# A change to a kernel

A Trainium2 kernel in raw Bass. Each change is traced through the code before it is run; then its result is given, and at the end why.

## The inputs

From the reference program:

~~~python
D_MODEL = 2048
BATCH = 1
SEQ = 256
DEPTH = 2
HEAD_DIM = 128
ROPE_THETA = 10000.0
NORM_EPS = 1e-6
A_HEADS = 8
A_WIDTH = A_HEADS * HEAD_DIM
DIL_CONFIGS = ((128, 1), (512, 4), (2048, 16))
B_HEADS = 4
B_VDIM = 2 * HEAD_DIM
B_WIDTH = B_HEADS * B_VDIM
Q_BLOCK = 128
C_HEADS = D_MODEL // HEAD_DIM
C_WIDTH = C_HEADS * HEAD_DIM
MOBA_BLOCK = 256
MOBA_TOPK = 3
MOBA_Q_CHUNK = 16
AB_IN = 3 * A_WIDTH + 3 * B_WIDTH + (A_WIDTH + B_WIDTH)
C_IN = 4 * C_WIDTH
N_AB = (DEPTH + 1) // 2
N_C = DEPTH // 2
DEPTH_2 = 1
GRID_W = 64
CTX_LEN = 256
EPS = 1e-6
D_SGU = D_MODEL // 4
SGU_HEADS = 4
SGU_HD = D_SGU // SGU_HEADS
SGU_CHUNK = 128
D_MLSTM = D_MODEL // 2
MLSTM_HEADS = 4
MLSTM_HD = D_MLSTM // MLSTM_HEADS
MLSTM_CHUNK = 128
QK_CONV = 3
D_POOL = D_MODEL // 4
POOL_WINDOWS = (2, 4, 8, 16)
POOL_GC = D_POOL // len(POOL_WINDOWS)
N_GATES = 2 * 2 * MLSTM_HEADS
OFF_U = 0
OFF_V = OFF_U + D_SGU
OFF_P = OFF_V + D_SGU
OFF_Q = OFF_P + D_POOL
OFF_O = OFF_Q + D_MLSTM
def setup_inputs(seed=0):
    out = dict(first_inputs(seed))
    for name, value in second_inputs(seed + 1).items():
        if name != "x":
            out[name + "_2"] = value
    return out
def setup_inputs(seed=0):
    import zlib
    import numpy as np
    out = dict(_drawn_inputs(seed))
    spreads = {}
    factors = {'norm_ab': 3.896,
     'subln_ab': 7.206,
     'norm_c': 8.0,
     'final_norm': 2.671,
     'ctx_2': 4.337,
     'c_ctx_2': 4.682,
     'ada_b_2': 2.958,
     'norm_mix_2': 4.111,
     'norm_ffn_2': 19.4,
     'sgu_norm_2': 8.0,
     'sgu_b_2': 4.645,
     'mlstm_norm_2': 41.325,
     'pool_scale_2': 3.379,
     'qk_conv_2': 3.021}
    for name, (base, spread) in spreads.items():
        noise = np.random.default_rng([zlib.crc32(name.encode()), seed]).standard_normal(out[name].shape)
        drawn = base * np.exp(spread * noise) if base else spread * noise
        out[name] = __import__('jax').numpy.asarray(drawn.astype(out[name].dtype))
    for name, factor in factors.items():
        out[name] = (out[name] * factor).astype(out[name].dtype)
    return out
~~~

## The kernel

This version passes the check below. Parts that the changes do not touch are left out, as marked.

~~~python
import math
from contextlib import ExitStack
import numpy as np
import concourse.bass as bass
from concourse import mybir
F32, F32R, BF16 = mybir.dt.float32, mybir.dt.float32r, mybir.dt.bfloat16
I32, U32 = mybir.dt.int32, mybir.dt.uint32
ALU, ACT, AX = mybir.AluOpType, mybir.ActivationFunctionType, mybir.AxisListType
P = 128
S = 256
T = S // P
D = 2048
# ... lines 13 to 18 left out
Q = K // KC
# ... lines 20 to 22 left out
GRID_W, WINDOWS = 64, (2, 4, 8, 16)
MH, MD = 4, 256
U_AT, V_AT, PL_AT, Q_AT, O_AT, K_AT, VM_AT, G_AT = 0, 512, 1024, 1536, 2560, 3584, 4608, 5632
PH, PK, NK = 8, 16, 128
# ... lines 27 to 49 left out
def window_tables():
    rows, cols = S // GRID_W, GRID_W
# ... lines 52 to 61 left out
def kernel_body(nc, A, out):
    ctx = ExitStack()
    with ctx:
# ... lines 65 to 67 left out
        XT_AT = X_AT + 16384
        RAW_AT = XT_AT + 32768
        WS_AT = RAW_AT + 32768
# ... lines 71 to 80 left out
        def sem(name):
            return ctx.enter_context(nc.semaphore(name))
# ... lines 83 to 134 left out
        order_neg = const("order_neg_sb", [P, 2, P])
# ... lines 136 to 138 left out
        m_from = const("m_from", [MH, 2, 2])
        m_to = const("m_to", [MH, 2, 2])
        decay_x = const("decay_x", [MH, 4, MH])
        col = const("col", [P, 64])
# ... lines 143 to 149 left out
        q_t = at("q_t", [P, 8, S], XT_AT)
        k_t = at("k_t", [P, 8, S], XT_AT + 8192)
        rows_of = [{n: at(f"row_c_{n}", [MH, 2, S], RAW_AT + 16384 + i * 2048) for i, n in enumerate(("i", "f", "b", "m", "a_true", "nm_true", "wk", "wp"))}]
        rows_of[0]["th"] = at("row_c_th", [MH, 2, S], rot_at)
        rows = {n: at(f"row_{n}", [MH, 2, S], XT_AT + 16384 + i * 2048) for i, n in enumerate(("i", "f", "b", "m", "a_true", "nm_true", "wk", "wp"))}
# ... lines 155 to 158 left out
        from_state = [at(f"from_state{i}", [P, MD + 1], WS_AT + 10368 + i * 1056) for i in range(2)]
        num = [at(f"num{i}", [P, MD + 1], WS_AT + 12480 + i * 1056) for i in range(2)]
        e_arg = [at(f"e_arg{i}", [P, P], WS_AT + 14592 + i * 512) for i in range(2)]
        p_t = [at(f"p_t{i}", [P, P], WS_AT + 15616 + i * 512) for i in range(2)]
        conv = [at(f"conv{i}", [P, S], WS_AT + 8256 + i * 1024) for i in range(2)]
        def state(d, hh, b):
            o = 5632 + (hh * 2 + b) * (MD + 1)
            return h[:, d, o:o + MD + 1]
# ... lines 167 to 229 left out
        bank = ctx.enter_context(nc.psum_tensor("bank", [P, 8, 512], F32))
        x_landed = [sem(f"x_landed{i}") for i in range(4)]
        eye_landed, c_landed, const_landed, aux_landed = (sem(n) for n in ("eye_landed", "c_landed", "const_landed", "aux_landed"))
        w_landed = [sem(f"w_landed{i}") for i in range(RAW)]
        out_stored = sem("out_stored")
        passed, passed_pool = sem("passed"), sem("passed_pool")
        raw_used = sem("raw_used")
        hi_ready = sem("hi_ready")
        chunk_multiplied = sem("chunk_multiplied")
        ada_landed = [sem(f"ada_landed{i}") for i in range(2)]
        ada_used = sem("ada_used")
        evacuated = sem("evacuated")
        norm_step, act_step = sem("norm_step"), sem("act_step")
        blocks_turned, hi_written, lo_written = sem("blocks_turned"), sem("hi_written"), sem("lo_written")
        second_ready = sem("second_ready")
        roped, qk_turned, qk_copied, scored, shifted = sem("roped"), sem("qk_turned"), sem("qk_copied"), sem("scored"), sem("shifted")
        exped, weighed, p_turned, p_copied, mixed, mix_taken = (sem(n) for n in ("exped", "weighed", "p_turned", "p_copied", "mixed", "mix_taken"))
        names = """silu_done acc_summed row_taken gates_multiplied ml_a ml_row ml_exp conv_turned convolved conv_silu conv_scaled
# ... lines 248 to 259 stand in the diff
        block = ctx.enter_context(nc.Block())
        plan = {}
        chunks = tiles = 0
        for name, n in (("ab_in", 16), ("ab_out", 4), ("c_in", 16), ("c_out", 4)):
            plan[name] = dict(n=n, c0=chunks, t0=tiles)
            chunks += n * Q
            tiles += n
        weights = {"ab_in": A["w_in_ab"][0], "ab_out": A["w_out_ab"][0], "c_in": A["w_in_c"][0], "c_out": A["w_out_c"][0]}
        for name, n, first in (("ctx", 4, K_AT), ("lat", 11, 0), ("mix_out", 4, 0), ("wq", 4, 0)):
            plan[name] = dict(n=n, c0=chunks, t0=tiles, **{"from": first})
            chunks += n * Q
            tiles += n + n % 2
        weights.update(ctx=A["w_in_2"][0], lat=A["w_in_2"][0], mix_out=A["w_out_2"][0], wq=A["peer_wq_2"][0])
# ... lines 273 to 300 left out
        def gemm_act(act, g, take=False):
            def tile(n, s, before=take):
                for kk in range(K):
# ... lines 304 to 309 left out
                    act.activation(w_hi[:, kk % WS, :], raw[:, q % RAW, kk % KC, :], ACT.Copy).then_inc(hi_ready, 1)
# ... lines 311 to 330 left out
        def gemm_dve(dve, g, take=None):
# ... lines 332 to 334 left out
            def step(n, s, before=True):
# ... lines 336 to 437 left out
        def split_hi_act(act, g, s):
# ... lines 439 to 442 left out
            act.activation(w_hi[:, s % WS, :], raw[:, q % RAW, s % KC, :], ACT.Copy).then_inc(hi_ready, 1)
# ... lines 444 to 494 left out
        def modulate(dve, i, v, k, to, last=True):
# ... lines 496 to 533 left out
        def layer_sp(sp, L):
# ... lines 535 to 546 left out
            first = Q // 2 if L["name"] == "ab" else 0
            for i in range(4 * Q):
                n, kk = out_slot(KC * i)
                sp.wait_ge(raw_used, KC * (g["c0"] + i + 1))
                sp.dma_start(raw[:, i % RAW, :, :], w[(kk // KC + first) % Q][:, :, n * N:(n + 1) * N]).then_inc(w_landed[i % RAW], 16)
        def layer_act(act, L):
            g = L["into"]
            for s in range(256):
# ... lines 555 to 559 left out
                if L["name"] == "ab" and s == 2:
                    act.wait_ge(rows_cleared, 1)
                    act.dma_start(acc[2][0:1, :], A["ada_b_rows"][:, 0, :]).then_inc(bias_row_landed, 16)
# ... lines 563 to 578 left out
        def take_tile_act(act, L, n):
# ... lines 580 to 582 left out
            for t in range(T):
                last = act.activation(h[:, t, at_:at_ + N], bank[:, 2 * (n % 2) + t, :], ACT.Silu if n % 4 == 0 else ACT.Copy,
                                      scale=small[:, 6 + t:7 + t])
            last.then_inc(evacuated, 1)
        def layer_pe(pe, L):
# ... lines 588 to 602 left out
            for s in range(64):
# ... lines 604 to 616 left out
                if n == 0 and kk % 2 == 0:
                    pe.wait_ge(y_low, L["p0"] + kk // 2 + 1)
                multiply_pe(pe, g, s, n, kk, y_block)
        def layer_dve(dve, L):
# ... lines 621 to 650 left out
            if not ab:
                dve.drain().then_inc(row_summed, 1)
            g = L["out"]
            for s in range(64):
# ... lines 655 to 662 left out
                if not ab:
                    if s in (16, 28):
                        sum_cols_dve(dve, (s - 16) // 12, 1)
                    if s == 28:
# ... lines 667 to 669 left out
                        last.then_inc(mod_ready, 1)
                    ctx_norm_dve(dve, s)
                split_lo_dve(dve, g, s)
                if ab and s == 6:
                    dve.wait_ge(bias_row_landed, 16)
# ... lines 675 to 927 left out
        def last_cols_pe(pe, i):
# ... lines 929 to 934 left out
            if i == K - 1:
                last.then_inc(acc_summed, 1)
        def last_cols_dve(dve):
            dve.wait_ge(acc_summed, 5)
# ... lines 939 to 942 left out
        def sum_row_pe(pe, i):
            pe.wait_ge(bias_row_landed, 16 * (i - 1))
            pe.wait_ge(row_summed, i - 1)
            for c in range(4):
                last = pe.matmul(bank[:, 4 + c, :], ones[:, :], acc[i][:, c * 512:(c + 1) * 512], start=True, stop=True)
            last.then_inc(row_multiplied, 1)
        def take_row_act(act, i):
            act.wait_ge(row_multiplied, i + 1)
            act.activation(m_row[i][:, :].rearrange("p (c n) -> p c n", c=4), bank[:, 4:8, :], ACT.Copy).then_inc(row_taken, 1)
# ... lines 952 to 960 left out
        def block_high_act(act, v, g, scale, shift, high):
# ... lines 962 to 964 left out
            for j in range(4):
                k = g % GQ * 4 + j
                act.activation(xg[:, g % 2, j * P:(j + 1) * P], bank[:, 4 + g % 4, j * P:(j + 1) * P], ACT.Identity,
                               scale=scale[:, k:k + 1], bias=shift[:, k:k + 1])
            act.drain()
            act.activation(group(high, g), xg[:, g % 2, :].rearrange("p (k n) -> p k n", k=4), ACT.Copy).then_inc(hi_written, 1)
# ... lines 971 to 988 left out
        def normalise_one_act(act, u, t, src, to):
            act.wait_ge(norm_step, PRE + 3 * u + 3)
            act.activation(to[:, t, :], src[:, t, :], ACT.Copy, scale=small[:, 6 + t:7 + t]).then_inc(second_ready, 1)
        def ctx_norm_act(act, s):
# ... lines 993 to 1005 left out
            if s == 34:
                act.wait_ge(mod_ready, 1)
# ... lines 1008 to 1040 left out
        def ctx_gemm_act(act):
            g = plan["ctx"]
            for s in range(4 * K):
# ... lines 1044 to 1054 left out
                if s == 15:
                    act.wait_ge(x_scaled, 1)
# ... lines 1057 to 1061 left out
                if s == 28:
                    act.activation(wg_parts[:, :, 0:16], wg[:, :, :], ACT.Copy).then_inc(wg_ready, 1)
# ... lines 1064 to 1071 left out
        def ctx_gemm_dve(dve):
            g = plan["ctx"]
            for s in range(4 * K):
# ... lines 1075 to 1082 left out
                if s in (8, 10):
                    t = (s - 8) // 2
                    done = dve.scalar_tensor_tensor(x[:, t, :], x[:, t, :], small[:, 6 + t:7 + t], row_w[:, :], ALU.mult, ALU.mult)
                    if t:
                        done.then_inc(x_scaled, 1)
# ... lines 1088 to 1096 left out
                if s == 30:
                    dve.wait_ge(wg_ready, 1)
                    dve.tensor_tensor(wg_parts[:, :, 16:32], wg[:, :, :], wg_parts[:, :, 0:16].bitcast(F32), ALU.subtract).then_inc(wg_ready, 1)
# ... lines 1100 to 1109 left out
        def lat_gemm_pe(pe):
            g = plan["lat"]
            for s in range(11 * K):
# ... lines 1113 to 1121 left out
                if s == 9:
                    pe.wait_ge(gates_added, 1)
# ... lines 1124 to 1134 left out
        def lat_gemm_act(act):
            g = plan["lat"]
            for s in range(11 * K):
# ... lines 1138 to 1159 left out
                if s == 104:
                    act.wait_ge(rows_cleared, 2)
                    act.dma_start(acc[3][0:1, :], A["ada_b_rows"][:, 1, :]).then_inc(bias_row_landed, 16)
                    act.dma_start(sgu_g[:, :], A["sgu_norm_2"].partition_broadcast(P)).then_inc(sgu_landed, 16)
# ... lines 1164 to 1182 left out
        def lat_gemm_dve(dve):
            g = plan["lat"]
            scans = ml_rows_dve(dve, 0)
            for s in range(11 * K):
# ... lines 1187 to 1197 left out
                if s == 67:
                    dve.wait_ge(ml_a, 2)
                    dve.tensor_copy(col[:, 0:16], bank[:, 4, 0:16])
                    dve.tensor_copy(col[:, 48:64], bank[:, 4, 48:64]).then_inc(coefs_taken, 1)
                    dve.memset(acc[1][:, :], 0.0)
                if s == 68:
                    dve.memset(acc[3][:, :], 0.0).then_inc(rows_cleared, 1)
# ... lines 1205 to 1209 left out
                if s == 173:
# ... lines 1211 to 1213 left out
                    dve.wait_ge(sgu_landed, 16)
# ... lines 1215 to 1218 left out
                for i in range(28):
                    if s == 72 + i * 11 // 3:
                        if i == 24:
                            dve.wait_ge(bias_row_landed, 32)
# ... lines 1223 to 1231 left out
        def ctx_gates_pe(pe, i):
            if i == 0:
                pe.wait_ge(wg_ready, 2)
            gate_blocks_pe(pe, range(8 * i, 8 * i + 8), lambda kk: (xc_hi[:, kk, :], xc_lo[:, kk, :]))
        def gates_act(act, u):
            act.wait_ge(gates_multiplied, u + 1)
            act.activation(gates_raw[:, :], bank[0:32, 4, 0:S], ACT.Copy).then_inc(gates_copied, 1)
        def gates_turn_pe(pe, u):
            pe.wait_ge(gates_copied, u + 1)
            for t in range(T):
                last = pe.matmul(bank[:, 5, t * 16:(t + 1) * 16], gates_raw[:, t * P:(t + 1) * P], both_parts[:, :], start=True, stop=True)
            last.then_inc(gates_turned, 1)
        def ctx_conv_pe(pe, i):
            if i == 0:
                pe.wait_ge(evacuated, PRE + plan["lat"]["t0"])
                pe.wait_ge(ml_row, 1)
# ... lines 1248 to 1252 left out
        def ctx_conv_act(act, i):
# ... lines 1254 to 1257 left out
            act.activation(conv_c[i % 2][:, :], bank[:, 4 + i % 4, 0:S], ACT.Copy, scale=conv_w[:, 8 + i, 1:2]).then_inc(conv_scaled, 1)
# ... lines 1259 to 1264 left out
        def ctx_conv_silu_act(act, i):
            act.wait_ge(convolved, i + 1)
            act.activation(k_tc[:, i, :], conv_c[i % 2][:, :], ACT.Silu).then_inc(conv_silu, 1)
        def ctx_cols_pe(pe, g):
            t, half = g // 2, g % 2
            pe.wait_ge(conv_silu, 8)
            for j in range(4):
                last = pe.transpose(bank[:, 4 + g, j * P:(j + 1) * P], k_tc[:, half * 4 + j, t * P:(t + 1) * P], eye[:, :])
            last.then_inc(k_turned, 1)
        def ctx_cols_act(act, g):
            t, half = g // 2, g % 2
            act.wait_ge(k_turned, g + 1)
            act.activation(h[:, t, CTX_K + half * N:CTX_K + (half + 1) * N], bank[:, 4 + g, :], ACT.Copy, scale=MD ** -0.5).then_inc(cols_taken, 1)
        def ctx_coefs_pe(pe):
            pe.wait_ge(ml_exp, 3)
            pe.wait_ge(decays_spread, 1)
            pe.wait_ge(cols_taken, 1)
# ... lines 1282 to 1285 left out
            pe.matmul(bank[:, 4, 48:64], ones[0:MH, :], decay_x[:, :, :].rearrange("h c n -> h (c n)"), start=True, stop=True).then_inc(ml_a, 1)
        def ctx_unit(j):
            return units(j // 8)[j % 8]
        def ctx_weigh_act(act, j):
            d, t, hh = ctx_unit(j)
            if j == 0:
                act.wait_ge(coefs_taken, 1)
# ... lines 1293 to 1296 left out
            act.activation(v_weighed_c[j % 2][:, MD:MD + 1], coef(0, d, t, hh), ACT.Copy).then_inc(upd_weighed, 1)
        def ctx_update_pe(pe, j):
            d, t, hh = ctx_unit(j)
            pe.wait_ge(cols_taken, 4)
            pe.wait_ge(coefs_taken, 1)
# ... lines 1302 to 1308 left out
        def ctx_update_dve(dve, j):
            d, t, hh = ctx_unit(j)
            dve.wait_ge(upd_multiplied, j + 1)
            ci = j // 8
# ... lines 1313 to 1317 left out
        def gates_dve(dve, u):
            dve.wait_ge(gates_turned, u + 1)
            dve.tensor_tensor(gates[:, :, :], bank[:, 5, 0:32].rearrange("p (t g) -> p t g", t=T), wide(gate_b[:, :].unsqueeze(1), [P, T, 16]),
                              ALU.add).then_inc(gates_added, 1)
# ... lines 1322 to 1332 left out
        def ml_rows_dve(dve, u):
            rows, r_, chunk = row_views(u)
# ... lines 1335 to 1339 left out
            dve.drain().then_inc(ml_row, 1)
            yield
            dve.wait_ge(ml_exp, 3 * u + 1)
            dve.tensor_scalar(r_("b"), r_("b"), 1.0, None, ALU.add)
            dve.drain().then_inc(ml_row, 1)
            yield
            dve.wait_ge(ml_exp, 3 * u + 2)
# ... lines 1347 to 1355 left out
            for ci in range(2):
                o = slice(ci * P, (ci + 1) * P)
                dve.drain()
                dve.tensor_copy(m_from[:, :, ci], m_now[:, :])
                dve.drain()
                for d in range(2):
                    dve.tensor_tensor_scan(rows["m"][:, d, o], ones[0:MH, :], rows["i"][:, d, o], m_now[:, d:d + 1], ALU.mult, ALU.max)
                yield
                dve.drain()
                dve.tensor_copy(m_to[:, :, ci], rows["m"][:, :, ci * P + P - 1])
                dve.drain()
                dve.tensor_tensor(m_now[:, :], rows["b"][:, :, ci * P + P - 1], m_to[:, :, ci], ALU.add)
                yield
            dve.drain()
            dve.tensor_tensor(r_("th"), r_("b"), r_("m"), ALU.add)
            dve.drain()
            dve.tensor_tensor(chunk("f"), chunk("i"), wide(m_to[:, :, :].unsqueeze(3), [MH, 2, 2, P]), ALU.subtract)
            yield
            dve.tensor_tensor(chunk("b"), wide(m_from[:, :, :].unsqueeze(3), [MH, 2, 2, P]), chunk("m"), ALU.subtract)
            dve.drain()
            dve.tensor_tensor(m_from[:, :, :], m_from[:, :, :], m_to[:, :, :], ALU.subtract)
            yield
            for d in range(2):
                step = -1 if d else 1
                dve.tensor_copy(rows["a_true"][:, d, :], rows["i"][:, d, ::step])
                dve.tensor_scalar(rows["nm_true"][:, d, :], rows["m"][:, d, ::step], -1.0, None, ALU.mult)
            dve.drain().then_inc(ml_row, 1)
            yield
            dve.wait_ge(ml_exp, 3 * u + 3)
            dve.tensor_tensor(decay_x[:, :, :], wide(m_from[:, :, :].rearrange("h d c -> h (d c)").unsqueeze(2), [MH, 4, MH]),
                              wide(eye[0:MH, 0:MH].unsqueeze(1), [MH, 4, MH]), ALU.mult).then_inc(decays_spread, 1)
            yield
        def ml_rows_act(act, u, part):
            rows, r_, _ = row_views(u)
            act.wait_ge(ml_row, 3 * u + part + 1)
            if part == 0:
                act.activation(r_("b"), r_("b"), ACT.Exp, scale=-1.0).then_inc(ml_exp, 1)
# ... lines 1393 to 1407 stand in the diff
        def conv_pe(pe):
            pe.wait_ge(ml_row, 4)
            for i, (at_, _, _, _) in enumerate(conv_blocks()):
                if i >= 4:
                    pe.wait_ge(convolved, C0 + i - 3)
                for t in range(T):
                    last = pe.transpose(bank[:, 4 + i % 4, t * P:(t + 1) * P], h[:, t, at_:at_ + P], eye[:, :])
                last.then_inc(conv_turned, 1)
                last_cols_pe(pe, i)
                if i == 4:
# ... lines 1418 to 1423 stand in the diff
            dve.wait_ge(conv_scaled, C0 + i + 1)
            dve.scalar_tensor_tensor(dst[:, 1:S], src[:, 0:S - 1], conv_w[:, b, 0:1], dst[:, 1:S], ALU.mult, ALU.add)
            dve.drain()
# ... lines 1427 to 1432 stand in the diff
                    act.drain()
                    act.wait_ge(conv_turned, C0 + i + 1)
                    act.activation(conv[i % 2][:, :], bank[:, 4 + i % 4, 0:S], ACT.Copy, scale=conv_w[:, b, 1:2]).then_inc(conv_scaled, 1)
                if i:
                    _, target, j, _ = blocks[i - 1]
                    act.wait_ge(convolved, C0 + i)
# ... lines 1439 to 1446 stand in the diff
        def keys_cols_pe(pe, g):
            t, half = g // 2, g % 2
            if g == 0:
                pe.wait_ge(conv_silu, C0 + 8)
            if g == 1:
                pe.wait_ge(pool_taken, 1)
            if g == 3:
                pe.wait_ge(cols_taken, 5)
            for j in range(4):
                last = pe.transpose(bank[:, KEY_BANK[g], j * P:(j + 1) * P], k_t[:, half * 4 + j, t * P:(t + 1) * P], eye[:, :])
            last.then_inc(k_turned, 1)
        def keys_cols_act(act, g):
            t, half = g // 2, g % 2
            act.wait_ge(k_turned, 4 + g + 1)
            act.activation(h[:, t, K_AT + half * 512:K_AT + half * 512 + 512], bank[:, KEY_BANK[g], :], ACT.Copy, scale=MD ** -0.5).then_inc(cols_taken, 1)
        def ml_cols_pe(pe):
            pe.wait_ge(ml_exp, 6)
            for q, n in enumerate(("wk", "wp", "i")):
                for d in range(2):
                    for t in range(T):
                        o = 64 + q * 16 + d * 8 + t * 4
                        pe.matmul(bank[:, 0, o:o + 4], rows[n][:, d, t * P:(t + 1) * P], eye[0:MH, 0:MH], start=True, stop=True)
            pe.wait_ge(decays_spread, 2)
# ... lines 1470 to 1483 stand in the diff
            for _ in range(2):
                next(steps)
            gate_u_dve(dve)
            for _ in range(2):
                next(steps)
            for i in range(16):
                if i < 6:
                    next(steps)
                if i == 6:
                    v_one_dve(dve)
# ... lines 1494 to 1505 stand in the diff
            gates_act(act, 1)
            act.dma_start(pool_w[:, :, :], A["pool_w_2"]).then_inc(aux_landed, 16)
            act.dma_start(pool_g[:, :], A["pool_scale_2"].partition_broadcast(P)).then_inc(aux_landed, 16)
            ml_rows_act(act, 1, 0)
            ml_rows_act(act, 1, 1)
            conv_act(act)
            act.wait_ge(acc_summed, 5)
            act.dma_start(mlstm_g[:, :], A["mlstm_norm_2"].partition_broadcast(P)).then_inc(mlstm_g_landed, 16)
            act.wait_ge(coefs_taken, 2)
        def ml_start_pe(pe):
            gate_blocks_pe(pe, range(K), lambda kk: (xt_hi[:, kk, :], xt_lo[:, kk, :]))
            gates_turn_pe(pe, 1)
            pe.wait_ge(gates_added, 2)
            ml_rows_pe(pe)
# ... lines 1520 to 1527 stand in the diff
            dve.wait_ge(mix_multiplied, 2)
            for t in range(T):
                dve.tensor_copy(v_one[:, t, :, 0:MD], h[:, t, VM_AT:VM_AT + 1024].rearrange("p (h d) -> p h d", h=MH))
                dve.memset(v_one[:, t, :, MD:MD + 1], 1.0)
        def units(ci):
            return [(d, 1 - ci if d else ci, hh) for d in range(2) for hh in range(MH)]
        def coef(q, d, t, hh):
            return col[:, q * 16 + d * 8 + t * 4 + hh:q * 16 + d * 8 + t * 4 + hh + 1]
        def update_act(act, w0, ci):
            for j, (d, t, hh) in enumerate(units(ci)):
                if j >= 2:
                    act.wait_ge(upd_multiplied, w0 + j - 1)
                act.activation(v_weighed[j % 2][:, :], v_one[:, t, hh, :], ACT.Copy, scale=coef(0, d, t, hh)).then_inc(upd_weighed, 1)
        UPDATE_BANK = (0, 4, 6)
        def update_pe(pe, w0, ci):
            for j, (d, t, hh) in enumerate(units(ci)):
# ... lines 1544 to 1546 left out
                for b in range(2):
                    o = K_AT + hh * MD + b * P
                    last = pe.matmul(bank[:, UPDATE_BANK[j % 3] + b, 0:MD + 1], h[:, t, o:o + P], v_weighed[j % 2][:, :], start=True, stop=True)
                last.then_inc(upd_multiplied, 1)
        def update_dve(dve, w0, ci):
            for j, (d, t, hh) in enumerate(units(ci)):
                dve.wait_ge(upd_multiplied, w0 + j + 1)
                decay = col[:, 48 + (d * 2 + ci) * 4 + hh:49 + (d * 2 + ci) * 4 + hh]
                for b in range(2):
                    st = state(d, hh, b)
                    last = dve.scalar_tensor_tensor(st, st, decay, bank[:, UPDATE_BANK[j % 3] + b, 0:MD + 1], ALU.mult, ALU.add)
                last.then_inc(upd_taken, 1)
# ... lines 1559 to 1598 stand in the diff
                        mix_high_act(act, 1)
                    d, t, hh = us[j - 2]
                    act.wait_ge(ml_taken, u0 + j - 1)
                    if j >= 4:
                        act.drain()
                    last = act.activation(square_y[j % 2][:, :], h[:, t, Q_AT + hh * MD:Q_AT + (hh + 1) * MD], ACT.Square,
                                          accum_out=small[:, 40 + 4 * t + hh:41 + 4 * t + hh])
            if ci:
                last.then_inc(out_square, 1)
        def unit_dve(dve, ci):
            us = units(ci)
            u0 = 8 * ci
# ... lines 1611 to 1616 stand in the diff
                den = n_[:, MD:MD + 1]
                floor = small[:, 10 + j % 2:11 + j % 2]
                dve.tensor_scalar(floor, den, coef(2, d, t, hh), None, ALU.max)
                dve.drain()
                dve.scalar_tensor_tensor(den, den, -1.0, floor, ALU.mult, ALU.max)
                dve.drain()
                dve.reciprocal(small[:, 8 + j % 2:9 + j % 2], den)
                dve.drain()
                o = h[:, t, Q_AT + hh * MD:Q_AT + (hh + 1) * MD]
                r = small[:, 8 + j % 2:9 + j % 2]
                if ci == 0:
                    last = dve.tensor_scalar(o, n_[:, 0:MD], r, None, ALU.mult)
# ... lines 1629 to 1651 stand in the diff
            pe.wait_ge(evacuated, PRE + plan["lat"]["t0"] + 12)
            pe.wait_ge(sgu_w_landed, 16)
            pe.wait_ge(mix_ready, 1)
            for t in range(T):
                for g in range(4):
                    last = pe.matmul(bank[:, t, g * P:(g + 1) * P], sgu_w[:, g, :], h[:, t, V_AT + g * P:V_AT + (g + 1) * P], start=True, stop=True)
            last.then_inc(mix_multiplied, 1)
        def windows_pe(pe):
            pe.wait_ge(windows_landed, 16)
# ... lines 1661 to 1671 left out
        def pooled_act(act):
            act.wait_ge(mix_multiplied, 2)
            for g in range(4):
                last = act.activation(pooled[g][:, :], pool_sums(g), ACT.Copy)
            last.then_inc(mix_scaled, 1)
        def gate_u_dve(dve):
# ... lines 1678 to 1682 left out
            last.then_inc(u_gated, 1)
        def pool_out_dve(dve):
# ... lines 1685 to 1687 left out
            last.then_inc(pool_taken, 1)
# ... lines 1689 to 1691 left out
        def mix_turn_pe(pe, p):
            g = TURNS[p]
            if p == 2:
                pe.wait_ge(ml_scaled, 16)
            if p == 4:
                pe.wait_ge(ml_taken, 16)
            if p >= 4:
                pe.wait_ge(lo_written, PRE + NG * 4 + p - 3)
                pe.wait_ge(y_ready, 2 * (p - 3))
# ... lines 1701 to 1704 left out
        def mix_high_act(act, p):
            act.wait_ge(blocks_turned, PRE + NG * 4 + p + 1)
            act.activation(group(xt_hi, TURNS[p]), bank[:, TURN_BANK[p], :].rearrange("p (k n) -> p k n", k=4), ACT.Copy).then_inc(hi_written, 1)
# ... lines 1708 to 1724 left out
        def mix_gemm_dve(dve):
# ... lines 1726 to 1729 left out
            dve.tensor_scalar(small[:, 16:24], small[:, 40:48], 1.0 / MD, EPS, ALU.mult, ALU.add).then_inc(out_root, 1)
# ... lines 1731 to 1744 left out
            dve.drain().then_inc(row_summed, 1)
            dve.wait_ge(chunk_multiplied, PRE + g["c0"] * KC + K * 4)
            take_gated(dve, 3, 1)
        def norm_y_dve(dve):
# ... lines 1749 to 1751 left out
            for half in range(2):
                for t in range(T):
                    for hh in (2 * half, 2 * half + 1):
                        y, o = (h[:, t, a + hh * MD:a + (hh + 1) * MD] for a in (Q_AT, O_AT))
                        dve.scalar_tensor_tensor(y, y, small[:, 32 + 4 * t + hh:33 + 4 * t + hh], o, ALU.mult, ALU.mult).then_inc(y_ready, 1)
# ... lines 1757 to 1816 left out
        def ffn_high_act(act, i):
# ... lines 1818 to 1822 left out
            act.activation(xt_hi[:, 2 * i:2 * i + 2, :], full[:, 2 * i:2 * i + 2, :], ACT.Copy).then_inc(hi_written, 1)
# ... lines 1824 to 1836 left out
        def part_high_act(act, g):
            t, c = part_columns(g)
            act.wait_ge(back_turned, g + 1)
            act.activation(parts[:, t, 0, c], bank[:, 6 + g % 2, :], ACT.Copy).then_inc(part_copied, 1)
# ... lines 1841 to 1844 left out
        def part_middle_act(act, g):
            t, c = part_columns(g)
            act.wait_ge(part_rest, g + 1)
            act.activation(parts[:, t, 1, c], rest[:, g % 2, :], ACT.Copy).then_inc(part_copied, 1)
# ... lines 1849 to 1936 left out
        def copy_pq_act(act, n):
            for t in range(T):
                act.wait_ge(pq_turned, T * n + t + 1)
                act.activation(pq_t[n % 2][:, t, :, :], bank[:, 4 + t, :].rearrange("p (k n) -> p k n", k=4), ACT.Copy).then_inc(pq_copied, 1)
# ... lines 1941 to 1950 left out
        def copy_keys_act(act, n):
            for t in range(T):
                act.wait_ge(keys_scored, T * n + t + 1)
                act.activation(scores(n, t), bank[:, 4 + t, :].rearrange("p (k n) -> p k n", k=4), ACT.Copy).then_inc(keys_copied, 1)
        def keep_keys_act(act, n):
            act.drain()
            act.activation(key_late[:, :, :], scores(n, 1), ACT.Copy).then_inc(keys_kept, 1)
# ... lines 1958 to 1999 left out
        def name_experts(dve, t):
# ... lines 2001 to 2038 left out
            for i in range(2):
# ... lines 2040 to 2044 left out
                step = 1 if t else PH
# ... lines 2046 to 2069 left out
        def take_choice_dve(dve, t):
# ... lines 2071 to 2077 left out
            dve.drain().then_inc(idx_ready, 1)
# ... lines 2079 to 2099 left out
        def gate_exp_act(act, t):
            act.wait_ge(gate_shifted, t + 1)
            act.activation(gate_f[:, t, :], gate_f[:, t, :], ACT.Exp).then_inc(gate_exped, 1)
# ... lines 2103 to 2404 left out
        def _(dve):
            dve_program(dve)
        @block.tensor
        def _(pe):
            pe_program(pe)
        @block.scalar
        def _(act):
            act_program(act)
        @block.gpsimd
        def _(pool):
# ... lines 2415 to 2417 left out
        def _(sp):
# ... lines 2419 to 2461 left out
~~~

## The check

Each version is built for the chip and then run in the instruction-level simulator with its race detector on. The run must end, and the outputs must be finite and agree with the reference within bounds. A version can fail by a data race, a semaphore race, a deadlock, NaN or inf, wrong values, a read of memory that it has not written, or a refusal by the build. The simulator fills memory that was never written with NaN and refuses most reads of bytes that still belong to an earlier tile. The race detector takes semaphore waits and drains, with what follows from them, as order. Queue order serves between TensorE's matmuls and transposes, except in the row-tile case below; on another engine it does not order a compute instruction's write after an earlier compute instruction's read, whatever the distance. It also counts as data races, when nothing orders them, two engines on one PSUM bank and 32-partition quadrant, reads included; two matmuls from different row tiles of one tiling mode into one bank and quadrant; and two Pool instructions in which different Q7 cores both read or both write the same 16 partitions, the cores being counted from each operand's start partition. A wait on an engine's compute instruction covers its earlier compute instructions. Most reads of SBUF or PSUM bytes last written under another tensor's name are refused, padding included.

## Change 1, to the kernel above

~~~diff
--- before.py
+++ after.py
@@ -248,12 +248,12 @@
             upd_weighed upd_multiplied upd_taken ml_weighted ml_scored ml_taken ml_mixed ml_exponent ml_exped ml_scaled
             mix_ready mix_multiplied mix_scaled mix_gelu mix_square out_root out_square full_ready part_copied part_rest part_low
             back_turned hf_stored pq_copied pq_turned keys_copied keys_kept keys_scored gate_shifted gate_exped chosen chosen_turned
-            rings_free half_spread halves_read placed one_hot weights_taken indices_copied values_high values_split values_multiplied vw_high vw_low gelued wg_ready idx_ready mix_squared mix_varied mix_rooted z_weighed y_turned y_high y_low row_summed rows_cleared bias_row_landed row_multiplied x_scaled mod_ready gates_added decays_spread coefs_taken k_turned cols_taken y_ready last_added last_squared last_root last_rooted out_scaled sgu_landed gates_copied gates_turned u_gated pool_taken sgu_w_landed windows_landed mlstm_g_landed"""
+            rings_free half_spread halves_read placed one_hot weights_taken indices_copied values_high values_split values_multiplied vw_high vw_low gelued wg_ready idx_ready mix_squared mix_varied mix_rooted z_weighed y_turned y_high y_low row_summed rows_cleared bias_row_landed row_multiplied x_scaled mod_ready gates_added decays_spread coefs_taken k_turned cols_taken y_ready last_added last_squared last_root last_rooted out_scaled sgu_landed gates_copied gates_turned u_gated pool_taken ml_stated sgu_w_landed windows_landed mlstm_g_landed"""
         (silu_done, acc_summed, row_taken, gates_multiplied, ml_a, ml_row, ml_exp, conv_turned, convolved, conv_silu, conv_scaled,
          upd_weighed, upd_multiplied, upd_taken, ml_weighted, ml_scored, ml_taken, ml_mixed, ml_exponent, ml_exped, ml_scaled,
          mix_ready, mix_multiplied, mix_scaled, mix_gelu, mix_square, out_root, out_square, full_ready, part_copied, part_rest, part_low,
          back_turned, hf_stored, pq_copied, pq_turned, keys_copied, keys_kept, keys_scored, gate_shifted, gate_exped, chosen, chosen_turned,
-         rings_free, half_spread, halves_read, placed, one_hot, weights_taken, indices_copied, values_high, values_split, values_multiplied, vw_high, vw_low, gelued, wg_ready, idx_ready, mix_squared, mix_varied, mix_rooted, z_weighed, y_turned, y_high, y_low, row_summed, rows_cleared, bias_row_landed, row_multiplied, x_scaled, mod_ready, gates_added, decays_spread, coefs_taken, k_turned, cols_taken, y_ready, last_added, last_squared, last_root, last_rooted, out_scaled, sgu_landed, gates_copied, gates_turned, u_gated, pool_taken, sgu_w_landed, windows_landed, mlstm_g_landed) = (sem(n) for n in names.split())
+         rings_free, half_spread, halves_read, placed, one_hot, weights_taken, indices_copied, values_high, values_split, values_multiplied, vw_high, vw_low, gelued, wg_ready, idx_ready, mix_squared, mix_varied, mix_rooted, z_weighed, y_turned, y_high, y_low, row_summed, rows_cleared, bias_row_landed, row_multiplied, x_scaled, mod_ready, gates_added, decays_spread, coefs_taken, k_turned, cols_taken, y_ready, last_added, last_squared, last_root, last_rooted, out_scaled, sgu_landed, gates_copied, gates_turned, u_gated, pool_taken, ml_stated, sgu_w_landed, windows_landed, mlstm_g_landed) = (sem(n) for n in names.split())
         rows_landed = [sem(f"rows_landed{i}") for i in range(4)]
         u_landed = [sem(f"u_landed{i}") for i in range(4)]
         v_landed = [sem(f"v_landed{i}") for i in range(4)]
@@ -1393,15 +1393,24 @@
             if part == 1:
                 act.activation(r_("b"), r_("b"), ACT.Ln).then_inc(ml_exp, 1)
             if part == 2:
-                for d in range(2):
-                    step = -1 if d else 1
-                    act.activation(rows["wk"][:, d, :], rows["f"][:, d, ::step], ACT.Exp)
-                    act.activation(rows["wp"][:, d, :], rows["b"][:, d, ::step], ACT.Exp)
-                act.activation(m_from[:, :, :], m_from[:, :, :], ACT.Exp)
-                for d in range(2):
-                    step = -1 if d else 1
-                    act.activation(rows["i"][:, d, :], rows["th"][:, d, ::step], ACT.Exp, scale=-1.0)
-                act.drain().then_inc(ml_exp, 1)
+                for _ in row_exps_act(act, u):
+                    pass
+        def row_exps_act(act, u):
+            rows = rows_of[u]
+            act.wait_ge(ml_row, 3 * u + 3)
+            for d in range(2):
+                step = -1 if d else 1
+                act.activation(rows["wk"][:, d, :], rows["f"][:, d, ::step], ACT.Exp)
+                yield
+                act.activation(rows["wp"][:, d, :], rows["b"][:, d, ::step], ACT.Exp)
+                yield
+            act.activation(m_from[:, :, :], m_from[:, :, :], ACT.Exp)
+            yield
+            for d in range(2):
+                step = -1 if d else 1
+                act.activation(rows["i"][:, d, :], rows["th"][:, d, ::step], ACT.Exp, scale=-1.0)
+                yield
+            act.drain().then_inc(ml_exp, 1)
         def conv_blocks():
             return [(K_AT + j * P, k_t, j, 8 + j) for j in range(8)] + [(Q_AT + j * P, q_t, j, j) for j in range(8)]
         C0 = 8
@@ -1418,6 +1427,8 @@
                     pool_pe(pe)
                 if i >= 12:
                     keys_cols_pe(pe, i - 12)
+                if i == 13:
+                    ml_cols_pe(pe)
         def conv_dve(dve, i):
             b = conv_blocks()[i][3]
             src, dst = bank[:, 4 + i % 4, 0:S], conv[i % 2]
@@ -1427,6 +1438,7 @@
             dve.scalar_tensor_tensor(dst[:, 0:S - 1], src[:, 1:S], conv_w[:, b, 2:3], dst[:, 0:S - 1], ALU.mult, ALU.add).then_inc(convolved, 1)
         def conv_act(act):
             blocks = conv_blocks()
+            exps = row_exps_act(act, 1)
             for i in range(len(blocks) + 1):
                 if i < len(blocks):
                     b = blocks[i][3]
@@ -1439,8 +1451,9 @@
                     act.activation(target[:, j, :], conv[(i - 1) % 2][:, :], ACT.Silu).then_inc(conv_silu, 1)
                 if i == 2:
                     pooled_act(act)
-                if i == 9:
-                    ml_rows_act(act, 1, 2)
+                if 7 <= i < 11:
+                    next(exps, None)
+                    next(exps, None)
                 if i >= 13:
                     keys_cols_act(act, i - 13)
         KEY_BANK = (1, 2, 3, 1)
@@ -1470,14 +1483,11 @@
             pe.matmul(bank[:, 0, 112:128], ones[0:MH, :], decay_x[:, :, :].rearrange("h c n -> h (c n)"), start=True, stop=True).then_inc(ml_a, 1)
         def scores_of(t, hh):
             return bank[:, 2 + t, hh * P:(hh + 1) * P]
-        def scores_pe(pe):
-            pe.wait_ge(conv_silu, C0 + 16)
-            pe.wait_ge(cols_taken, 7)
-            for t in range(T):
-                tok = slice(t * P, (t + 1) * P)
-                for hh in range(MH):
-                    for b in range(2):
-                        pe.matmul(scores_of(t, hh), k_t[:, hh * 2 + b, tok], q_t[:, hh * 2 + b, tok], start=b == 0, stop=b == 1)
+        def scores_pe(pe, t):
+            tok = slice(t * P, (t + 1) * P)
+            for hh in range(MH):
+                for b in range(2):
+                    pe.matmul(scores_of(t, hh), k_t[:, hh * 2 + b, tok], q_t[:, hh * 2 + b, tok], start=b == 0, stop=b == 1)
         def ml_start_dve(dve):
             gates_dve(dve, 1)
             steps = ml_rows_dve(dve, 1)
@@ -1494,12 +1504,14 @@
                 if i == 7:
                     pool_out_dve(dve)
                 conv_dve(dve, i)
-                if i == 13:
+                if i == 11:
                     for _ in steps:
                         pass
             dve.wait_ge(ml_a, 4)
+            dve.wait_ge(acc_summed, 5)
+            dve.tensor_copy(col[:, :], bank[:, 0, 64:128])
             last_cols_dve(dve)
-            dve.tensor_copy(col[:, :], bank[:, 0, 64:128]).then_inc(coefs_taken, 1)
+            dve.drain().then_inc(coefs_taken, 1)
         def ml_start_act(act):
             act.dma_start(sgu_w[:, :, :], A["sgu_w_2"]).then_inc(sgu_w_landed, 16)
             act.dma_start(windows[:, :, :, :], A["windows"]).then_inc(windows_landed, 16)
@@ -1520,8 +1532,9 @@
             spatial_pe(pe)
             windows_pe(pe)
             conv_pe(pe)
-            ml_cols_pe(pe)
-            scores_pe(pe)
+            pe.wait_ge(conv_silu, C0 + 16)
+            pe.wait_ge(cols_taken, 7)
+            scores_pe(pe, 0)
             pe.wait_ge(cols_taken, 8)
             pe.wait_ge(coefs_taken, 2)
         def v_one_dve(dve):
@@ -1559,40 +1572,53 @@
         def unit_pe(pe, ci):
             us = units(ci)
             u0 = 8 * ci
-            def first(j):
+            def exponent(j):
                 d, t, hh = us[j]
                 tok = slice(t * P, (t + 1) * P)
                 if j >= 2:
-                    pe.wait_ge(ml_weighted, u0 + j - 1)
+                    pe.wait_ge(ml_exponent, u0 + j - 1)
                 o = bank[:, j % 2, 0:P]
                 pe.matmul(o, rows["a_true"][:, d, tok], pick[:, hh, :], start=True, stop=False)
                 pe.matmul(o, pick[:, hh, :], rows["nm_true"][:, d, tok], start=False, stop=True).then_inc(ml_scored, 1)
-            def second(j):
+            def from_state(j):
                 d, t, hh = us[j]
                 tok = slice(t * P, (t + 1) * P)
                 if j >= 2:
+                    pe.wait_ge(ml_scaled, u0 + j - 1)
+                for b in range(2):
+                    last = pe.matmul(bank[:, 6 + j % 2, 0:MD + 1], q_t[:, hh * 2 + b, tok], state(d, hh, b), start=b == 0, stop=b == 1)
+                last.then_inc(ml_stated, 1)
+            def weighted(j):
+                d, t, hh = us[j]
+                if j >= 2:
                     pe.wait_ge(ml_taken, u0 + j - 1)
-                o = bank[:, 6 + j % 2, 0:MD + 1]
-                for b in range(2):
-                    pe.matmul(o, q_t[:, hh * 2 + b, tok], state(d, hh, b), start=b == 0, stop=b == 1)
                 pe.wait_ge(ml_weighted, u0 + j + 1)
                 pe.matmul(bank[:, 4 + j % 2, 0:MD + 1], p_t[j % 2][:, :], v_one[:, t, hh, :], start=True, stop=True).then_inc(ml_mixed, 1)
-            first(0)
+            exponent(0)
+            exponent(1)
+            if ci == 0:
+                scores_pe(pe, 1)
             for j in range(8):
-                if j < 7:
-                    first(j + 1)
-                second(j)
+                from_state(j)
+                if j + 2 < 8:
+                    exponent(j + 2)
+                weighted(j)
         def unit_act(act, ci):
             us = units(ci)
             u0 = 8 * ci
+            def exp(j):
+                act.wait_ge(ml_exponent, u0 + j + 1)
+                act.activation(e_arg[j % 2][:, :], e_arg[j % 2][:, :], ACT.Exp).then_inc(ml_exped, 1)
+            exp(0)
             for j in range(10):
+                if j + 1 < 8:
+                    exp(j + 1)
                 if j < 8:
-                    act.wait_ge(ml_exponent, u0 + j + 1)
-                    act.activation(e_arg[j % 2][:, :], e_arg[j % 2][:, :], ACT.Exp).then_inc(ml_exped, 1)
-                if 1 <= j < 9:
-                    d, t, hh = us[j - 1]
-                    act.wait_ge(ml_mixed, u0 + j)
-                    act.activation(from_state[(j - 1) % 2][:, :], bank[:, 6 + (j - 1) % 2, 0:MD + 1], ACT.Copy, scale=coef(1, d, t, hh)).then_inc(ml_scaled, 1)
+                    d, t, hh = us[j]
+                    if j >= 2:
+                        act.wait_ge(ml_taken, u0 + j - 1)
+                    act.wait_ge(ml_stated, u0 + j + 1)
+                    act.activation(from_state[j % 2][:, :], bank[:, 6 + j % 2, 0:MD + 1], ACT.Copy, scale=coef(1, d, t, hh)).then_inc(ml_scaled, 1)
                 if ci and j >= 2:
                     if j == 9:
                         mix_high_act(act, 0)
@@ -1611,6 +1637,7 @@
             def finish(j):
                 d, t, hh = us[j]
                 dve.wait_ge(ml_scaled, u0 + j + 1)
+                dve.wait_ge(ml_mixed, u0 + j + 1)
                 n_ = num[j % 2]
                 dve.tensor_tensor(n_[:, :], bank[:, 4 + j % 2, 0:MD + 1], from_state[j % 2][:, :], ALU.add)
                 dve.drain()
@@ -1629,23 +1656,28 @@
                 else:
                     last = dve.scalar_tensor_tensor(o, n_[:, 0:MD], r, o, ALU.mult, ALU.add)
                 last.then_inc(ml_taken, 1)
+            def exponent(j):
+                d, t, hh = us[j]
+                dve.wait_ge(ml_scored, u0 + j + 1)
+                dve.tensor_tensor(e_arg[j % 2][:, :], bank[:, j % 2, 0:P], order_neg[:, d, :], ALU.add).then_inc(ml_exponent, 1)
+            exponent(0)
+            exponent(1)
             for j in range(9):
                 if j < 8:
                     d, t, hh = us[j]
-                    dve.wait_ge(ml_scored, u0 + j + 1)
-                    dve.tensor_tensor(e_arg[j % 2][:, :], bank[:, j % 2, 0:P], order_neg[:, d, :], ALU.add).then_inc(ml_exponent, 1)
+                    dve.wait_ge(ml_exped, u0 + j + 1)
+                    dve.scalar_tensor_tensor(p_t[j % 2][:, :], scores_of(t, hh), MD ** -0.5, e_arg[j % 2][:, :], ALU.mult, ALU.mult).then_inc(ml_weighted, 1)
                 if j:
                     finish(j - 1)
-                if j < 8:
-                    d, t, hh = us[j]
+                else:
+                    dve.drain()
+                if j + 2 < 8:
+                    exponent(j + 2)
                 if ci and j < 8:
                     if j == 0:
                         dve.wait_ge(mlstm_g_landed, 16)
                     o = h[:, t, O_AT + hh * MD:O_AT + (hh + 1) * MD]
                     dve.tensor_tensor(o, o, mlstm_g[:, hh * MD:(hh + 1) * MD], ALU.mult)
-                if j < 8:
-                    dve.wait_ge(ml_exped, u0 + j + 1)
-                    dve.scalar_tensor_tensor(p_t[j % 2][:, :], scores_of(t, hh), MD ** -0.5, e_arg[j % 2][:, :], ALU.mult, ALU.mult).then_inc(ml_weighted, 1)
         def pool_sums(g):
             return bank[:, 2 + g // 2, (g % 2) * S:(g % 2 + 1) * S]
         def spatial_pe(pe):
~~~

### Trace

1. The diff in order.
- Names: `ml_stated` is added to the string and to the tuple, both times between `pool_taken` and `sgu_w_landed`.
- `row_exps_act`: the third part of `ml_rows_act` becomes a generator over `wk`, `wp`, `m_from`, `i`, ending in `ml_exp`.
- `conv_pe`: `ml_cols_pe` (bank 0, columns 64:128) moves to i == 13.
- `conv_act`: the exponentials are spread over i = 7..10.
- `scores_pe(pe, t)`: bank 2+t, with its waits moved to the caller.
- `ml_start_dve`: the generator is drained at i == 11; `col` is copied before `last_cols_dve`, after a wait on `acc_summed`; `coefs_taken` moves to a drain.
- `ml_start_pe`: only the scores for t = 0 remain.
- `unit_pe`, `unit_act`, `unit_dve`: a deeper pipeline over banks 0/1, 4/5, 6/7 and over `e_arg`, `p_t`, `from_state`.

2. Names. Does shadowing break anything? `def from_state(j)` is local to `unit_pe`, which does not use the SBUF list of that name. `unit_act` and `finish` in `unit_dve` index the outer list. String and tuple agree in position. For u = 0, `row_exps_act` waits `3 * u + 3`, the same value as `3 * u + part + 1` for part 2. This closes. The line that appends to `rows_of` is left out.

3. Generator length. Yields: two per d (4), one for `m_from`, two more, so 7. ACT calls `next` twice at i = 7, 8, 9, 10, so 8 times; the eighth runs `act.drain().then_inc(ml_exp, 1)` and ends on the default `None`. `ml_exp` therefore reaches 6 at i = 10.

4. Can ACT at i = 7 hang on `ml_row` 6? DVE calls `next(steps)` 2 + 2 + 6 = 10 times by i = 5. The printed part of `ml_rows_dve` has 10 yields, the third `ml_row` increment falling before the ninth; some lines are left out. One hidden yield would put it at the tenth call, i = 5; with none it is earlier, but the tenth call would wait for `ml_exp` 6 at i = 5. In the passing version ACT gave that at i = 9, which needs `convolved` past conv 5, so none would have deadlocked. Two hidden yields would have put the `ml_row` increment at i = 13 while ACT waited for it at i = 9, also a deadlock. So there is one, and `ml_row` 6 precedes `conv_dve(5)`. ACT at i = 7 already needs `convolved` C0+7, from `conv_dve(6)`. It closes.

5. DVE at i == 11 and PE at i == 13. DVE finishes `conv_dve(11)`, then waits `ml_exp` 6 from ACT i = 10. ACT i = 10 needs `conv_turned` C0+11 and `convolved` C0+10, both earlier. DVE then gives `decays_spread` 2. PE at i = 13 waits `ml_exp` 6 and `decays_spread` 2; the chain behind these needs PE only through i = 11. No cycle.

6. Bank 0 under the moved `ml_cols_pe`. Could DVE still be reading the spatial result in bank 0? `gate_u_dve` is issued before the step that drains into `ml_row` 6, and `ml_exp` 6 follows that, so the read is finished. The bank of `last_cols_pe` is left out. If it is bank 0, PE writes it at i = 14 and 15 after `ml_cols_pe`; a DVE copy of bank 0 after `ml_a` 4 alone could then collide. The new `dve.wait_ge(acc_summed, 5)` closes that, since the increment is at i == K - 1 = 15.

Does a later `start=True` in that bank destroy columns 64:128? The Trainium skill's PSUM page says the flag clears bits, not data, over the bank and quadrants. Both results were already read after both writers in the passing version, so their columns are disjoint. `ml_cols_pe`'s own groups are single matmuls.

7. After `acc_summed` 5, PE may still run `keys_cols_pe(3)` in bank 1 and scores in bank 2 beside `last_cols_dve`. Could that collide? Key turn 0 overwrites all of bank 1 and turn 1 all of bank 2, turn 2 all of bank 3, during the period in which the last-column sums accumulate, so those sums cannot live there. Bank 0 is next written by `exponent(0)`, after PE's `pe.wait_ge(coefs_taken, 2)`. That increment is on a drain after both the `col` copy and `last_cols_dve`; it also orders `col` for ACT and later DVE readers.

8. Scores. `units(0)` has t = 0 for j = 0..3, t = 1 for j = 4..7. DVE's read of bank 2 at j = 0 follows `ml_exped` 1, from `ml_exponent` 1, from `ml_scored` 1, from PE's `exponent(0)` after `scores_pe(pe, 0)`. Bank 3 is first read at j = 4, after `exponent(4)`, which PE issues after `scores_pe(pe, 1)`. Bank 3 held key turn 2, released by `cols_taken` 7. It closes.

9. PE's bank reuse.
- `exponent(j)`, bank j%2: waits `ml_exponent` j-1, DVE's read of j-2.
- `from_state(j)`, bank 6+j%2: waits `ml_scaled` j-1, ACT's read of j-2.
- `weighted(j)`, bank 4+j%2: waits `ml_taken` j-1, `finish(j-2)`.

The four bank pairs are disjoint. For ci = 0 the first trips follow `coefs_taken` 2, `cols_taken` 8 and `conv_silu` C0+16, which implies all conv readers of banks 4..7 are done.

10. SBUF reuse.
- `e_arg`: `exponent(j+2)` overwrites what DVE's weighing of j read. Queue order would not suffice; `finish(j - 1)` drains in between, and at j = 0 the `else: dve.drain()` does. ACT's in-place Exp was awaited by `ml_exped`.
- `p_t[j%2]`: PE's read in `weighted(j-2)` is covered by `ml_mixed` in `finish(j-2)`, run on the trip before.
- `from_state[j%2]`: ACT waits `ml_taken` u0+j-1. For ci = 1, j = 0 and 1, `exp(0)` waits `ml_exponent` 9, a DVE increment later than `finish(7)`.
- `num` and `small`: the intervening `finish` drains.

`finish` formerly got the PE product through `ml_scaled`; the new `ml_mixed` wait replaces that.

11. Deadlock in the unit loop. With E = DVE exponent, X = ACT Exp, W = weighing, F = finish, S = scaling, st and w = PE:
- PE: exp0, exp1, st0, exp2 (E0), w0 (W0), st1, exp3 (E1), w1 (W1), st2 (S0), exp4 (E2), w2 (F0, W2).
- DVE: E0, E1, W0 (X0), E2 (exp2), W1 (X1), F0 (S0, w0), E3 (exp3), W2 (X2), F1 (S1, w1), E4.
- ACT: X0, X1, S0 (st0), X2 (E2), S1 (st1), X3 (E3), S2 (F0, st2).

Each need stands earlier. Middle trip: X5 needs E5, which follows F2, needing S2 and w2; ACT issues S2 before X5. Last trip: F7 needs S7 (F5, st7) and w7 (F5, W7). No cycle.

12. Phase ends. ACT no longer waits `ml_mixed` 8 before `update_act`. Could `update_pe` overwrite bank 5 while `finish(7)` reads it? The former ACT wait did not cover `finish(7)` either, so that ordering needed some other wait; lines 1544 to 1546 and the program order are left out. Banks 0/1 are safe since `weighted(7)` waits `ml_weighted` 8. Banks 6/7 follow ACT's scaling through `upd_weighed`, or `ml_scaled` 16 for `mix_turn_pe` p == 2. `ml_taken` 16 still guards p == 4.

ACT at j = 9 waits for `mix_turn_pe`, which PE reaches after `weighted(7)`; that needs X7, issued at j = 6. It closes.

13. Correction to step 4's reach: it rests on the passing version for one hidden yield, and DVE's later drain at i == 11 works with that same count. No fault is found. The riskiest new access is the copy of bank 0 beside PE's last column sums, closed by `dve.wait_ge(acc_summed, 5)`; next is the early overwrite of `e_arg`, closed by the drains. The forecast is that the version passes, with the remaining risk in left-out lines.

Verdict before the run: it passes the check (chance of passing: 87 in 100).

### Result

The version passed the check. It also gave the right result on a Trainium2 chip.

## Why change 1 passed

A near version failed with a data race:

~~~text
RaceCondition: Single-core race (core 0)
WRITE(e_arg0_145) without proper synchronization with prior op READ(e_arg0_145) which is DVE instruction #1735, but this WRITE is only synchronized with DVE instructions through #1733.
Prior Instruction I-3493 : DVE TensorScalarPtr wait:S[ml_exped]>=1 out=[dt.float32@p_t0_147_set:[[128, 128], [1, 128]]] in=[dt.float32@bank_set+1024:[[4096, 128], [1, 128]], 0.0625, dt.float32@e_arg0_145_set:[[128, 128], [1, 128]]] op0=AluOpType.mult reverse0=False op1=AluOpType.mult reverse1=False apply_transpose=False is_tensor_scalar_addr=False is_scalar_tensor_tensor=True is_tensor_tensor_scan=False negate_second_output=False  update:S[ml_weighted]++1
[cut]
~~~

From that version to this one:

~~~diff
--- before.py
+++ after.py
@@ -1670,4 +1670,6 @@
                 if j:
                     finish(j - 1)
+                else:
+                    dve.drain()
                 if j + 2 < 8:
                     exponent(j + 2)
~~~

The easiest place to break was the reuse of `e_arg` on trip j = 0 of `unit_dve`. The weighing reads `e_arg[0]`, and `exponent(2)` then writes the same buffer on the same engine. The check states the deciding rule: outside TensorE, queue order does not order a compute instruction's write after an earlier compute instruction's read.

No semaphore supplies the order. PE's `exponent(2)` waits `ml_exponent` 1, so the `ml_scored` 3 that DVE awaits covers only DVE's `exponent(0)`.

On later trips `finish(j - 1)` drains between the weighing and `exponent(j + 2)`. At j = 0 no `finish` runs, and `else: dve.drain()` supplies the order.

The near version lacks exactly that branch. Its message names the prior read: the multiply into `p_t0` with `wait:S[ml_exped]>=1`, reading `e_arg0`, DVE instruction #1735. The write is ordered only through #1733, likely `exponent(0)`. The unnamed writer is likely `exponent(2)`. The near version on a chip: not run.

The trace in hindsight. The forecast was right. Step 10 decided it: "at j = 0 the `else: dve.drain()` does", the pair that the near version's message bears out. 

Steps 2, 4, 6 and 12 lean partly on left-out lines. Step 4's one hidden yield is inferred from the passing version, and the recount of ten printed yields against ten calls by i = 5 supports it. Step 6 left one question unasked: whether `start=True` in `ml_cols_pe` at i == 13 could clear bits under a sum still open in `last_cols_pe`, whose bank is not printed. The pass settles that, and step 12's doubt over bank 5, for the simulator's check; the right result on the chip agrees.

To carry over. When a software pipeline refills a two-slot buffer on the engine that has just read it, check the first trip separately: a drain inside the previous item's finishing work is absent there, and the check's rule gives queue order no force for a write after a read on VectorE.
